# A change to a kernel

A Trainium2 kernel in raw Bass. Each change is traced through the code before it is run; then its result is given, and at the end why.

## The inputs

From the reference program:

~~~python
D_MODEL = 1024
BATCH = 1
SEQ = 512
DEPTH = 1
N_SUBLAYERS = 3
N_MOD = 3
D_FF = 2816
POOL_WINDOWS = (2, 4, 8, 16)
POOL_GROUPS = len(POOL_WINDOWS)
POOL_WIDTH = D_MODEL // 2
POOL_GROUP_DIM = POOL_WIDTH // POOL_GROUPS
N_HEADS = 8
QK_NOPE_DIM = 64
QK_ROPE_DIM = 32
V_HEAD_DIM = 64
QK_HEAD_DIM = QK_NOPE_DIM + QK_ROPE_DIM
Q_LORA_RANK = 384
KV_LORA_RANK = 256
MLA_WIDTH = N_HEADS * V_HEAD_DIM
ROPE_THETA = 10000.0
Q_BLOCK = 128
ATTN_SCALE = 1.0 / math.sqrt(QK_HEAD_DIM)
NORM_EPS = 1e-6
IN_SPLITS = (POOL_WIDTH, Q_LORA_RANK, KV_LORA_RANK, QK_ROPE_DIM, D_MODEL, D_MODEL)
IN_WIDTH = sum(IN_SPLITS)
kernel_name = "hybrid_pool_mla_macaron_adaln"
~~~

The reference program's inputs, by name, type and shape:

~~~text
x: float32 [1, 512, 1024]
c: float32 [1, 1024]
positions: int32 [1, 512]
w_ada: float32 [1, 1024, 9216]
b_ada: float32 [1, 9216]
norm_ffn1: float32 [1, 1024]
w_ffn1_in: float32 [1, 1024, 5632]
w_ffn1_out: float32 [1, 2816, 1024]
norm_mix: float32 [1, 1024]
w_in: float32 [1, 1024, 3232]
pool_grp: float32 [1, 4, 128, 128]
pool_scale: float32 [1, 512]
w_pool_proj: float32 [1, 512, 1024]
q_a_norm: float32 [1, 384]
w_q_up: float32 [1, 384, 768]
kv_a_norm: float32 [1, 256]
w_kv_up: float32 [1, 256, 1024]
q_norm_nope: float32 [1, 64]
q_norm_rope: float32 [1, 32]
k_norm_nope: float32 [1, 64]
k_norm_rope: float32 [1, 32]
w_mla_proj: float32 [1, 512, 1024]
w_out: float32 [1, 1024, 1024]
norm_ffn2: float32 [1, 1024]
w_ffn2_in: float32 [1, 1024, 5632]
w_ffn2_out: float32 [1, 2816, 1024]
~~~

## The kernel

This version passes the check below. Parts that the changes do not touch are left out, as marked.

~~~python
from contextlib import ExitStack
import concourse.bass as bass
from concourse import mybir
ALU = mybir.AluOpType
ACT = mybir.ActivationFunctionType
F32 = mybir.dt.float32
F32R = mybir.dt.float32r
AX_X = mybir.AxisListType.X
P = 128
D = 1024
S = 512
D_FF = 2816
EPS = 1e-6
KD = D // P
NF = D_FF // P
NFH = NF // 2
IN_ELEMS = 2 * KD * P
OUT_ELEMS = NFH * P
ADA_COLS = 512
ADA_GROUPS = 9 * D // ADA_COLS
ADA_START = 2 * D // ADA_COLS
# ... lines 22 to 32 left out
LAT = Q_RANK + KV_RANK + ROPE
# ... lines 34 to 36 left out
TOK = S // P
ATTN_SCALE = 1.0 / HEAD ** 0.5
LAT_COLS = [(0, 256), (256, 256), (512, 160)]
# ... lines 40 to 42 left out
LAT_AT, UPOOL_AT, KV_AT, Q_AT, PP_AT, GATE_AT, MLA_AT, WOUT_AT = 0, 3, 5, 6, 8, 10, 18, 20
# ... lines 44 to 47 left out
PS_AT = LG_AT + Q_TILES + KV_TILES
# ... lines 49 to 51 left out
def program(nc, x_t, c_t, gains, b_ada, w_ada, w_ffn_in, w_ffn_out, w_mix, mix_consts, positions, consts, out):
    ctx = ExitStack()
    with ctx:
        cursor = [16512]
        def place(name, shape, dt=F32, at=None):
            size = 4
            for n in shape[1:]:
                size *= n
            if at is None:
                at = cursor[0]
                cursor[0] += (size + 31) // 32 * 32
            assert at + size <= 229344, (name, at + size)
            return nc.alloc_sbuf_tensor_at(name, shape, dt, offset=at)
        def sem(name):
            return ctx.enter_context(nc.semaphore(name))
        x = place("x", [P, KD, S])
        h_hi = place("h_hi", [P, KD, S], F32R)
        h_lo = place("h_lo", [P, KD, S], F32R)
# ... lines 70 to 72 left out
        ident = place("ident", [P, P])
        ones = place("ones", [P, P])
        mod = place("mod", [P, 72])
# ... lines 76 to 78 left out
        c_act = place("c_act", [P, KD])
        gain_mod = place("gain_mod", [P, KD])
        out_gate = place("out_gate", [P, KD])
        var = place("var", [P, 4])
# ... lines 83 to 88 stand in the diff
        ssq = place("ssq", [P, S])
        ada_acc = place("ada_acc", [P, ADA_COLS])
        phase_at = cursor[0]
        silu_g = scaled[:, 0, :]
        prod = scaled[:, 1, :]
        square = scaled[:, 0, :]
        diag = h32[:, 0, :]
        ada_raw = place("ada_raw", [P, KD // 2, ADA_COLS], at=phase_at)
        act_at = phase_at + 4 * 4 * ADA_COLS
        ada_first = place("ada_first", [P, ADA_START, KD, ADA_COLS], at=act_at)
# ... lines 99 to 102 left out
        br_pool = place("br_pool", [P, KD, S], at=phase_at + 8 * kib)
# ... lines 104 to 106 left out
        lat = place("lat", [P, TOK, LAT], at=phase_at + 24 * kib)
# ... lines 108 to 122 left out
        tanh_mla = place("tanh_mla", [P, KD, S], at=phase_at + 80 * kib)
# ... lines 124 to 147 left out
        bank = [ctx.enter_context(nc.psum_tensor(f"bank{i}", [P, S], F32)) for i in range(8)]
        ADA_BANK, STAT_BANK = bank[6], bank[7]
# ... lines 150 to 152 left out
        ada_first_in = [sem(f"ada_first_in{i}") for i in range(ADA_START)]
        ada_in = [sem(f"ada_in{i}") for i in range(4)]
# ... lines 155 to 157 left out
        c_ready = sem("c_ready")
        ones_ready = sem("ones_ready")
        ada_step = sem("ada_step")
        ada_summed = sem("ada_summed")
# ... lines 162 to 168 stand in the diff
        small = sem("small")
        diag_ready = sem("diag_ready")
        rstd_wide = sem("rstd_wide")
# ... lines 172 to 178 stand in the diff
        act_hi_done = sem("act_hi_done")
        act_done = sem("act_done")
        out_ready = sem("out_ready")
        out_evac = sem("out_evac")
# ... lines 183 to 185 left out
        lat_ready = sem("lat_ready")
        lat_evac = sem("lat_evac")
        u_ready = sem("u_ready")
# ... lines 189 to 229 left out
        mla_ready = sem("mla_ready")
        merged_ready = sem("merged_ready")
# ... lines 232 to 241 stand in the diff
        @block.sync
        def _(sp):
            def load_w(src, slot, size, lo_count):
                if lo_count is not None:
                    sp.wait_ge(lo_done, lo_count)
# ... lines 247 to 253 stand in the diff
                    load_ada(group + s, 4 - 4 * s + kt)
            def ffn(f, after):
                n0 = FIRST_CHUNK[f]
                def up(i, last):
                    for s in range(2):
                        j = 2 * i + s
                        if last:
                            load_w(w_ffn_out[f, s], s, OUT_ELEMS, n0 + j + 1)
                        else:
                            load_w(w_ffn_in[f, j + 2], s, IN_ELEMS, n0 + j + 1)
# ... lines 264 to 268 left out
                def down(i, ada, last):
                    for s in range(4):
                        q = 4 * i + s
                        if last and s >= 2:
                            if after:
                                after(s - 2)
                        else:
                            load_w(w_ffn_out[f, q + 2], s % 2, OUT_ELEMS, n0 + NF + q + 1)
                        if ada and s in ada:
                            half_ada(ADA_START + NFH + i, s // 2)
                with sp.Fori(0, 2) as i:
                    down(i, (0, 2) if f == 0 else None, False)
                down(2, (0,) if f == 0 else None, False)
                down(3, None, True)
            sp.dma_start(x[:, :, :], x_t).then_inc(x_in, 16)
            sp.dma_start(c_raw[:, :], c_t).then_inc(const_in, 16)
            sp.dma_start(gain[:, :], gains).then_inc(const_in, 16)
            sp.dma_start(bias_ada[:, :], b_ada).then_inc(const_in, 16)
            sp.dma_start(ident[:, :], consts[:, 0:P]).then_inc(const_in, 16)
            for g in range(ADA_START):
                for half in range(2):
# ... lines 290 to 297 stand in the diff
                load_w(w_mix[k, :, 0:MIX_SIZES[k]], k % 2, MIX_SIZES[k], MIX_CHUNK + k - 1)
            ffn(0, mix_w)
            sp.wait_ge(stat_ready, 2)
            sp.dma_start(mixc[:, :], mix_consts).then_inc(mixc_in, 16)
            sp.dma_start(pos_int[:, :], positions).then_inc(mixc_in, 16)
            for k in range(2, GATE_AT):
                mix_w(k)
            with sp.Fori(GATE_AT // 2, len(MIX_SIZES) // 2) as i:
                for s in range(2):
                    load_w(w_mix[2 * i + s], s, SLOT, MIX_CHUNK + 2 * i + s - 1)
# ... lines 308 to 310 left out
            with sp.Fori(0, KD) as m:
                sp.wait_ge(out_evac, 2 * KD + m + 3)
                sp.dma_start(out[m], x[:, bass.ds(m, 1), :].rearrange("p a s -> p (a s)")).then_inc(stored, 16)
            sp.wait_ge(stored, 16 * KD)
        @block.tensor
        def _(pe):
            def product(dst, stationary, moving, start, stop):
                (a_hi, a_lo), (b_hi, b_lo) = stationary, moving
                nc.tensor.matmul(dst, a_hi, b_hi, start=start, stop=False)
                nc.tensor.matmul(dst, a_lo, b_hi, start=False, stop=False)
                return nc.tensor.matmul(dst, a_hi, b_lo, start=False, stop=stop)
            def w_tile(slot, t):
                cols = slice(t * P, (t + 1) * P)
                return w_hi[slot][:, cols], w_lo[slot][:, cols]
            def reduce_ada(group, acc_steps):
                pe.wait_ge(ada_step, acc_steps)
                pe.wait_ge(mod_ready, group)
                for c in range(4):
# ... lines 329 to 342 stand in the diff
                    for s in range(2):
                        j = 2 * i + s
                        pe.wait_ge(lo_done, n0 + j + 1)
# ... lines 346 to 354 stand in the diff
                        last.then_inc(pe_used, 1)
# ... lines 356 to 362 stand in the diff
                        for half in range(2):
                            pe.wait_ge(lo_done, n0 + NF + 2 * m + half + 1)
                            pe.wait_ge(act_done, NF * f + NFH * (half + 1))
                            for k in range(NFH):
                                last = product(bank[4 + mm][:, :], w_tile(half, k),
# ... lines 368 to 383 stand in the diff
                return slice(t * P, (t + 1) * P)
            def chunk(k):
                pe.wait_ge(lo_done, MIX_CHUNK + k + 1)
                return (MIX_CHUNK + k) % 2
            def w_cols(slot, a, n):
                return w_hi[slot][:, a:a + n], w_lo[slot][:, a:a + n]
# ... lines 390 to 415 stand in the diff
                    for t in range(TOK):
                        last = nc.tensor.transpose(bank[r][:, toks(t)], lat[:, t, ft * P:(ft + 1) * P], ident[:, :])
                    last.then_inc(lat_t_ready, 1)
                slot = chunk(KV_AT)
                pe.wait_ge(u_evac, 4)
                pe.wait_ge(lat_lo_done, Q_TILES + KV_TILES)
                for kv in range(2):
                    for t in range(TOK):
                        for k in range(KV_TILES):
                            last = product(bank[(5 + 4 * kv + t) % 8][:, :],
# ... lines 426 to 428 left out
                for c in range(2):
                    slot = chunk(Q_AT + c)
# ... lines 431 to 443 left out
                for m in range(KD):
                    if m % 4 == 0:
                        slot = chunk(PP_AT + m // 4)
# ... lines 447 to 506 left out
                for m in range(KD):
                    if m % 4 == 0:
                        slot = chunk(MLA_AT + m // 4)
                    if m < 2:
                        pe.wait_ge(tanh_done, 2 * HEADS - 1 + m)
                    for k in range(4):
                        if m == 0:
                            pe.wait_ge(attn_lo_done, k + 1)
                        last = product(bank[(4 + m) % 8][:, :], w_tile(slot, m % 4 * 4 + k),
                                       (attn_hi[:, k, :], attn_lo[:, k, :]), k == 0, k == 3)
                    last.then_inc(mla_ready, 1)
                pe.wait_ge(merged_ready, 2)
                for c in range(4):
# ... lines 520 to 536 stand in the diff
            norm(2)
            ffn(1)
        @block.scalar
        def _(act):
            def split(pair, slot, size, used=None):
                act.wait_ge(raw_in[slot], 16 * (pair + 1))
# ... lines 543 to 567 stand in the diff
            def mixer():
# ... lines 569 to 587 stand in the diff
                        .then_inc(msq_done, 1)
                act.wait_ge(mvar_ready, 1)
                nc.scalar.activation(mstd[:, 0:3 * TOK], mvar[:, 0:3 * TOK], ACT.Sqrt).then_inc(mstd_ready, 1)
# ... lines 591 to 594 left out
                nc.scalar.activation(sin[:, :, 0:16], angle[0][:, :, :], ACT.Sin, scale=-1.0).then_inc(trig_ready, 1)
# ... lines 596 to 616 left out
                def head_squares(qk, half, width):
                    act.wait_ge(msq_used, 4 - 2 * qk + half)
# ... lines 619 to 638 left out
                for g in range(POOL_TILES):
                    act.wait_ge(group_ready, g + 1)
                    nc.scalar.activation(group_hi[:, g, :], bank[(5 + g) % 8][:, :], ACT.Copy,
                                         scale=mixc[:, PS_AT + g:PS_AT + g + 1]).then_inc(group_hi_done, 1)
                mix_split(9)
                act.wait_ge(q_evac, 8)
                head_squares(0, 0, HEAD)
# ... lines 646 to 651 stand in the diff
                    act.wait_ge(proj_ready, m + 1)
                    copy(br_pool[:, m, :], bank[(1 + m) % 8][:, :], proj_evac)
                for h in range(HEADS):
                    act.wait_ge(qk_t_ready, 2 * h + 1)
                    copy(q_t[0:HEAD, h, :], bank[(1 + 2 * h) % 8][0:HEAD, :], q_t_evac)
                act.wait_ge(q_t_evac, HEADS)
                def head(i, s, half):
                    h = HEADS // 2 * half + 2 * i + s
                    copy(q_now[0:HEAD, :], q_t[0:HEAD, bass.ds(h, 1), :].rearrange("p a s -> p (a s)"), q_now_ready)
# ... lines 661 to 666 left out
                    def gate(g):
# ... lines 668 to 672 left out
                        nc.scalar.activation(dst, bank[4 + g][:, :], ACT.Tanh, scale=0.5).then_inc(tanh_done, 1)
# ... lines 674 to 678 left out
                for half in range(2):
                    with act.Fori(0, HEADS // 4) as i:
                        for s in range(2):
                            head(i, s, half)
                for f in range(4):
                    act.wait_ge(attn_t_ready, f + 1)
                    copy(attn_hi[:, f, :], bank[f][:, :], attn_hi_done)
                for m in range(KD):
                    if m % 4 == 0:
# ... lines 688 to 693 stand in the diff
                    else:
                        split(FIRST_CHUNK[1] // 2, 0, IN_ELEMS, (pe_used, FFN_USED[1] - 1))
# ... lines 696 to 702 stand in the diff
                    for s in range(2):
                        j = 2 * i + s
                        split((n0 + s + 1) // 2 + i, 1 - s, OUT_ELEMS if last and s else IN_ELEMS,
                              (pe_used, u0 + j) if not (first and f == 0 and s == 0) else None)
                        act.wait_ge(pe_used, u0 + j + 1)
                        act.wait_ge(gu_evac, NF * f + j + 2)
                        nc.scalar.activation(silu_g, bank[2 * s][:, :], ACT.Silu).then_inc(silu_done, 1)
                        act.wait_ge(gu_evac, NF * f + j + 3)
                        nc.scalar.activation(act_hi[f][:, bass.ds(j, 1), :], prod, ACT.Copy).then_inc(act_hi_done, 1)
                up(0, True, False)
# ... lines 713 to 718 stand in the diff
                        if not (last and s == 3):
                            split((n0 + NF + s + 1) // 2 + 2 * i, (s + 1) % 2, OUT_ELEMS, (pe_used, u0 + q))
                        elif after:
                            after()
                        if s % 2:
# ... lines 724 to 730 stand in the diff
            act.wait_ge(const_in, 64)
            nc.scalar.activation(c_act[:, :], c_raw[:, :], ACT.Silu).then_inc(c_ready, 1)
            act.wait_ge(x_in, 16)
            nc.scalar.activation(square, x[:, 0, :], ACT.Square).then_inc(sq_done, 1)
            with act.Fori(1, KD) as m:
                square_x(m, m)
            norm(0)
            split(0, 0, IN_ELEMS)
# ... lines 739 to 743 left out
        @block.vector
        def _(dve):
            links = [0]
            def link(ins):
                links[0] += 1
                ins.then_inc(small, 1)
                dve.wait_ge(small, links[0])
            def split(n, slot, size):
                dve.wait_ge(hi_done, n + 1)
# ... lines 753 to 772 stand in the diff
            def keep_mod(group):
                dve.wait_ge(ada_summed, group + 1)
# ... lines 775 to 787 stand in the diff
                    .then_inc(var_ready, 1)
# ... lines 789 to 797 stand in the diff
                    .then_inc(diag_ready, 1)
            def modulation(l):
                scale, gate = mod[:, 3 * KD * l + KD:3 * KD * l + 2 * KD], mod[:, 3 * KD * l + 2 * KD:3 * KD * (l + 1)]
                return scale, gate
            def modulated(l):
                scale, _ = modulation(l)
# ... lines 804 to 819 stand in the diff
                def tt(dst, a, b, op):
                    return nc.vector.tensor_tensor(dst, a, b, op)
# ... lines 822 to 825 left out
                def rsqrt(n):
                    r, w = mrstd[:, 0:n], mnewton[:, 0:n]
                    link(nc.vector.reciprocal(r, mstd[:, 0:n]))
                    link(tt(w, r, r, ALU.mult))
                    link(tt(w, w, mvar[:, 0:n], ALU.mult))
                    link(ts(w, w, -0.5, 1.5, ALU.mult, ALU.add))
# ... lines 832 to 838 stand in the diff
                        ALU.mult))
                for fn in range(2):
                    red = angle[fn][:, :, :]
                    link(ts(turns, ang, 1.0 / (2.0 * 3.141592653589793), 0.25 * fn, ALU.mult, ALU.add))
                    link(ts(turns, turns, MAGIC, MAGIC, ALU.add, ALU.subtract))
                    src = ang
                    for part in TWO_PI:
                        link(nc.vector.scalar_tensor_tensor(out=red, in0=turns, scalar=-part, in1=src,
                                                            op0=ALU.mult, op1=ALU.add))
# ... lines 848 to 880 left out
                def pool(g):
# ... lines 882 to 895 left out
                    nc.vector.scalar_tensor_tensor(out=window[g % 2][:, 0:S], in0=src[:, 16:16 + S],
                                                   scalar=1.0 / (2 << g), in1=u_pad[:, g, 16:16 + S],
                                                   op0=ALU.mult, op1=ALU.subtract).then_inc(pooled_ready, 1)
                def pooled_low(g):
                    dve.wait_ge(pooled_hi_done, g + 1)
                    tt(pooled_lo[:, g, :], window[g % 2][:, 0:S], pooled_hi[:, g, :].bitcast(F32),
                       ALU.subtract).then_inc(pooled_lo_done, 1)
                mix_split(5)
                for r in range(Q_TILES + KV_TILES):
                    ft = (r + Q_TILES) % (Q_TILES + KV_TILES)
                    dve.wait_ge(lat_hi_done, r + 1)
                    nc.vector.scalar_tensor_tensor(out=lat_lo[:, ft, :], in0=bank[r][:, :],
                                                   scalar=mixc[:, LG_AT + ft:LG_AT + ft + 1],
                                                   in1=lat_hi[:, ft, :].bitcast(F32), op0=ALU.mult,
                                                   op1=ALU.subtract).then_inc(lat_lo_done, 1)
# ... lines 911 to 925 left out
                for t in range(TOK):
                    tt(qk_tok[:, 1, t, :, NOPE:HEAD], a[:, t, :].unsqueeze(1).broadcast_to([P, HEADS, ROPE]),
                       b[:, t, :].unsqueeze(1).broadcast_to([P, HEADS, ROPE]), ALU.add).then_inc(k_rope_done, 1)
# ... lines 929 to 952 left out
                for g in range(POOL_TILES):
                    dve.wait_ge(group_hi_done, g + 1)
                    nc.vector.scalar_tensor_tensor(out=group_lo[:, g, :], in0=bank[(5 + g) % 8][:, :],
                                                   scalar=mixc[:, PS_AT + g:PS_AT + g + 1],
                                                   in1=group_hi[:, g, :].bitcast(F32), op0=ALU.mult,
                                                   op1=ALU.subtract).then_inc(group_lo_done, 1)
# ... lines 959 to 980 left out
                tt(k[:, :, 0:NOPE], k[:, :, 0:NOPE], gains_of(KG_AT, NOPE), ALU.mult).then_inc(qk_tok_ready, 1)
# ... lines 982 to 996 left out
                def head(i, s, half):
# ... lines 998 to 1002 left out
                    def gate(g):
                        if not half:
                            dve.wait_ge(tanh_done, 2 * h + g + 1)
                            part = br_pool[:, bass.ds(2 * (2 * i + s) + g, 1), :].rearrange("p a s -> p (a s)")
                            nc.vector.scalar_tensor_tensor(out=part, in0=scaled[:, g, :], scalar=1.0, in1=part,
                                                           op0=ALU.add, op1=ALU.mult).then_inc(gated, 1)
# ... lines 1009 to 1024 left out
                for half in range(2):
                    with dve.Fori(0, HEADS // 4) as i:
                        for s in range(2):
                            head(i, s, half)
                for f in range(4):
# ... lines 1030 to 1052 stand in the diff
                    else:
                        split(FIRST_CHUNK[1], 0, IN_ELEMS)
# ... lines 1055 to 1064 stand in the diff
                    for s in range(2):
                        j = 2 * i + s
                        split(n0 + j + 1, 1 - s, OUT_ELEMS if last and s else IN_ELEMS)
                        if f == 0:
                            add_ada(ADA_START + i, range(4 * s, 4 * s + 4))
                        if not (f == 0 and first and s == 0):
                            dve.wait_ge(act_done, NF * f + j)
                        dve.wait_ge(silu_done, NF * f + j + 1)
                        nc.vector.tensor_tensor(prod, silu_g, bank[2 * s + 1][:, :], ALU.mult).then_inc(gu_evac, 1)
                        dve.wait_ge(act_hi_done, NF * f + j + 1)
# ... lines 1075 to 1088 stand in the diff
                    for s in range(4):
                        q = NF + 4 * i + s
                        if not (last and s == 3):
# ... lines 1092 to 1097 stand in the diff
                            m = 2 * i + s // 2
                            dve.wait_ge(pe_used, u0 + q + 1)
                            xm = x[:, bass.ds(m, 1), :]
# ... lines 1101 to 1128 stand in the diff
            ffn(0, lambda: mix_split(0))
            norm(1)
            modulated(1)
            mixer()
# ... lines 1133 to 1138 stand in the diff
           w_mla_proj, w_out, norm_ffn2, w_ffn2_in, w_ffn2_out):
    import numpy as np
    import concourse.bacc as bacc
    from concourse.bass_utils import run_bass_kernel_spmd
    def cols(v):
        return np.asarray(v).reshape(-1, P).T
    ffn_in = [np.asarray(w)[0].reshape(KD, P, 2, NF, P).transpose(3, 1, 2, 0, 4).reshape(NF, P, IN_ELEMS)
              for w in (w_ffn1_in, w_ffn2_in)]
    ffn_out = [np.asarray(w)[0].reshape(2, NFH, P, KD, P).transpose(3, 0, 2, 1, 4).reshape(2 * KD, P, OUT_ELEMS)
               for w in (w_ffn1_out, w_ffn2_out)]
    w = np.asarray(w_in)[0]
    at = np.cumsum([0, 512, LAT, D, D])
# ... lines 1151 to 1153 left out
    def tiles(m, per_chunk):
        kt, mt = m.shape[0] // P, m.shape[1] // P
# ... lines 1156 to 1167 left out
    first = np.arange(1, 17)
# ... lines 1169 to 1194 left out
~~~

## The check

Each version is built for the chip and then run in the instruction-level simulator with its race detector on. The run must end, and the outputs must be finite and agree with the reference within bounds. A version can fail by a data race, a semaphore race, a deadlock, NaN or inf, wrong values, a read of memory that it has not written, or a refusal by the build. The simulator fills memory that was never written with NaN and refuses most reads of bytes that still belong to an earlier tile. The race detector takes semaphore waits and drains, with what follows from them, as order. Queue order serves between TensorE's matmuls and transposes, except in the row-tile case below; on another engine it does not order a compute instruction's write after an earlier compute instruction's read, whatever the distance. It also counts as data races, when nothing orders them, two engines on one PSUM bank and 32-partition quadrant, reads included; two matmuls from different row tiles of one tiling mode into one bank and quadrant; and two Pool instructions in which different Q7 cores both read or both write the same 16 partitions, the cores being counted from each operand's start partition. A wait on an engine's compute instruction covers its earlier compute instructions. Most reads of SBUF or PSUM bytes last written under another tensor's name are refused, padding included.

## Change 1, to the kernel above

~~~diff
--- before.py
+++ after.py
@@ -83,6 +83,7 @@
         std = place("std", [P, 4])
         rstd = place("rstd", [P, 4])
         newton = place("newton", [P, 4])
+        warm = place("warm", [P, 8])
         scaled_at = cursor[0]
         scaled = place("scaled", [P, 2, S])
         h32 = place("h32", [P, 2, S])
@@ -162,7 +163,6 @@
         mod_ready = sem("mod_ready")
         sq_done = sem("sq_done")
         sq_added = sem("sq_added")
-        ssq_clear = sem("ssq_clear")
         stat_ready = sem("stat_ready")
         var_ready = sem("var_ready")
         std_ready = sem("std_ready")
@@ -172,7 +172,7 @@
         scaled_ready = sem("scaled_ready")
         h32_ready = sem("h32_ready")
         h_hi_ready = sem("h_hi_ready")
-        h_ready = sem("h_ready")
+        h_ready = [sem("h_ready_even"), sem("h_ready_odd")]
         gu_ready = sem("gu_ready")
         silu_done = sem("silu_done")
         gu_evac = sem("gu_evac")
@@ -232,10 +232,11 @@
         merged_hi_done = sem("merged_hi_done")
         merged_lo_done = sem("merged_lo_done")
         gated = sem("gated")
+        mla_gated = sem("mla_gated")
         inv_done = sem("inv_done")
         k_rope_done = sem("k_rope_done")
         block = ctx.enter_context(nc.Block())
-        chunk_used = ([(lat_ready, 2 * c + 2) for c in range(3)] + [(u_ready, 2 * c + 2) for c in range(2)]
+        chunk_used = ([(lat_ready, TOK * (c + 1)) for c in range(3)] + [(u_ready, 2 * c + 2) for c in range(2)]
                       + [(kv_ready, 8), (q_ready, 4), (group_ready, 4)] + [(proj_ready, 4 * c + 4) for c in range(2)]
                       + [(gate_ready, 2 * c + 2) for c in range(HEADS)] + [(mla_ready, 4 * c + 4) for c in range(2)]
                       + [(pe_used, FFN_CHUNKS + c + 1) for c in range(4)])
@@ -247,7 +248,7 @@
                 sp.dma_start(w_raw[slot][:, 0:size], src).then_inc(raw_in[slot], 16)
             def load_ada(group, kt, wait=True):
                 if wait:
-                    sp.wait_ge(ada_step, 8 * group + kt - 3)
+                    sp.wait_ge(ada_step, 8 * (group - ADA_START) + kt - 3)
                 sp.dma_start(ada_raw[:, kt % 4, :], w_ada[group, kt]).then_inc(ada_in[kt % 4], 16)
             def half_ada(group, s):
                 for kt in range(4):
@@ -290,8 +291,8 @@
                     kts = slice(4 * half, 4 * half + 4)
                     sp.dma_start(ada_first[:, g, kts, :], w_ada[g, kts].rearrange("k p c -> p k c"))\
                         .then_inc(ada_first_in[g], 16)
-            for s in range(2):
-                load_w(w_ffn_in[0, s], s, IN_ELEMS, None)
+                if g >= ADA_START - 2:
+                    load_w(w_ffn_in[0, g % 2], g % 2, IN_ELEMS, None)
             for kt in range(4):
                 load_ada(ADA_START, kt, False)
             def mix_w(k):
@@ -329,14 +330,27 @@
                     last = nc.tensor.matmul(ADA_BANK[:, bass.ds(4 * group + c, 1)], ada_acc[:, c * P:(c + 1) * P],
                                             ones[:, 0:1], start=True, stop=True)
                 last.then_inc(ada_summed, 1)
+            def first_ada(group):
+                pe.wait_ge(ada_first_in[group], 32)
+                if group:
+                    pe.wait_ge(mod_ready, group)
+                for c in range(4):
+                    for kt in range(KD):
+                        last = nc.tensor.matmul(ADA_BANK[:, 4 * group + c:4 * group + c + 1],
+                                                ada_first[:, group, kt, c * P:(c + 1) * P], c_act[:, kt:kt + 1],
+                                                start=kt == 0, stop=kt == KD - 1)
+                last.then_inc(ada_summed, 1)
             def norm(l):
-                pe.wait_ge(sq_added, KD * (l + 1))
+                pe.wait_ge(sq_added, (KD - 1) * (l + 1))
+                pe.wait_ge(sq_done, KD * (l + 1))
                 for t in range(4):
-                    last = nc.tensor.matmul(STAT_BANK[:, t:t + 1], ssq[:, t * P:(t + 1) * P], ones[:, 0:1],
-                                            start=True, stop=True)
+                    cols = slice(t * P, (t + 1) * P)
+                    nc.tensor.matmul(STAT_BANK[:, t:t + 1], ssq[:, cols], ones[:, 0:1], start=True, stop=False)
+                    last = nc.tensor.matmul(STAT_BANK[:, t:t + 1], square[:, cols], ones[:, 0:1],
+                                            start=False, stop=True)
                 last.then_inc(stat_ready, 1)
                 pe.wait_ge(diag_ready, l + 1)
-                nc.tensor.matmul(bank[4][:, :], ones[:, :], diag, start=True, stop=True).then_inc(rstd_wide, 1)
+                nc.tensor.matmul(bank[0][:, :], ones[:, :], diag, start=True, stop=True).then_inc(rstd_wide, 1)
             def ffn(f):
                 n0 = FIRST_CHUNK[f]
                 def up(i, first):
@@ -346,9 +360,9 @@
                         pe.wait_ge(gu_evac, NF * f + j + 1)
                         for k in range(KD):
                             if first and s == 0:
-                                pe.wait_ge(h_ready, KD * 2 * f + k + 1)
-                            if f == 0 and s == 1 and k == KD // 2:
-                                reduce_ada(ADA_START + i, 8 * (ADA_START + i) + 8)
+                                pe.wait_ge(h_ready[k % 2], KD * f + k // 2 + 1)
+                            if f == 0 and not first and s == 0 and k == KD // 2:
+                                reduce_ada(ADA_START + i - 1, 8 * i)
                             for gu in range(2):
                                 last = product(bank[2 * s + gu][:, :], w_tile(s, gu * KD + k),
                                                (h_hi[:, k, :], h_lo[:, k, :]), k == 0, k == KD - 1)
@@ -356,7 +370,7 @@
                 up(0, True)
                 with pe.Fori(1, NFH) as i:
                     up(i, False)
-                def down(i, ada):
+                def down(i):
                     for mm in range(2):
                         m = 2 * i + mm
                         pe.wait_ge(out_evac, KD * 2 * f + m + 1)
@@ -368,16 +382,10 @@
                                                (act_hi[f][:, half * NFH + k, :], act_lo[f][:, half * NFH + k, :]),
                                                half + k == 0, half * k == NFH - 1)
                             last.then_inc(pe_used, 1)
-                        if mm and ada:
-                            g = ADA_START + NFH + i
-                            reduce_ada(g, 8 * g + 8)
-                if f == 0:
-                    with pe.Fori(0, 3) as i:
-                        down(i, True)
-                    down(3, False)
-                else:
-                    with pe.Fori(0, 4) as i:
-                        down(i, False)
+                            if f == 0 and mm == 0 and half == 0:
+                                reduce_ada(ADA_START + NFH + i - 1, 8 * (NFH + i))
+                with pe.Fori(0, 4) as i:
+                    down(i)
             def h_pair(k, cols=slice(0, S)):
                 return h_hi[:, k, cols], h_lo[:, k, cols]
             def toks(t):
@@ -390,26 +398,27 @@
             def mixer():
                 for cg, (_, n) in enumerate(LAT_COLS):
                     slot = chunk(LAT_AT + cg)
-                    for t in range(TOK):
-                        r = 2 * cg + t // 2
-                        if r >= 4 and t % 2 == 0:
-                            pe.wait_ge(lat_evac, r - 3)
-                        for k in range(KD):
-                            if cg == 0 and t == 0:
-                                pe.wait_ge(h_ready, KD + k + 1)
-                            last = product(bank[r % 4][:, t % 2 * n:(t % 2 + 1) * n], h_pair(k, toks(t)),
-                                           w_cols(slot, k * n, n), k == 0, k == KD - 1)
-                        if t % 2:
+                    order = ([(t, k) for k in range(KD) for t in range(TOK)] if cg == 0
+                             else [(t, k) for t in range(TOK) for k in range(KD)])
+                    for t, k in order:
+                        if cg == 0 and t == 0:
+                            pe.wait_ge(h_ready[k % 2], KD // 2 + k // 2 + 1)
+                        if cg == 2 and k == 0:
+                            pe.wait_ge(lat_evac, t + 1)
+                        last = product(bank[(4 * cg + t) % 8][:, 0:n], h_pair(k, toks(t)),
+                                       w_cols(slot, k * n, n), k == 0, k == KD - 1)
+                        if k == KD - 1:
                             last.then_inc(lat_ready, 1)
                 for c in range(2):
                     slot = chunk(UPOOL_AT + c)
                     for g in range(2):
+                        pe.wait_ge(lat_evac, TOK + 2 * c + g + 1)
                         for k in range(KD):
                             last = product(bank[4 + 2 * c + g][:, :], w_tile(slot, g * KD + k), h_pair(k),
                                            k == 0, k == KD - 1)
                         last.then_inc(u_ready, 1)
                 pe.wait_ge(latn_ready, 1)
-                pe.wait_ge(lat_evac, 6)
+                pe.wait_ge(lat_evac, 3 * TOK)
                 pe.wait_ge(u_evac, 1)
                 for r in range(Q_TILES + KV_TILES):
                     ft = (r + Q_TILES) % (Q_TILES + KV_TILES)
@@ -520,17 +529,19 @@
                     slot = chunk(WOUT_AT + c)
                     for g in range(2):
                         m = 2 * c + g
-                        pe.wait_ge(out_evac, KD + m + 1)
+                        if m >= 4:
+                            pe.wait_ge(out_evac, KD + m - 1)
                         for k in range(KD):
                             if m == 0:
                                 pe.wait_ge(merged_lo_done, k + 1)
-                            last = product(bank[4 + g][:, :], w_tile(slot, g * KD + k), h_pair(k),
+                            last = product(bank[4 + m % 4][:, :], w_tile(slot, g * KD + k), h_pair(k),
                                            k == 0, k == KD - 1)
                     last.then_inc(pe_used, 1)
             pe.wait_ge(ones_ready, 1)
             norm(0)
+            pe.wait_ge(c_ready, 1)
             for g in range(ADA_START):
-                reduce_ada(g, 8 * g + 8)
+                first_ada(g)
             ffn(0)
             norm(1)
             mixer()
@@ -543,25 +554,21 @@
                 if used:
                     act.wait_ge(*used)
                 nc.scalar.activation(w_hi[slot][:, 0:size], w_raw[slot][:, 0:size], ACT.Copy).then_inc(hi_done, 1)
+            def load_table(n, func):
+                nc.scalar.activation(warm[:, n:n + 1], ident[:, 0:1], func)
             def square_x(m, count):
                 act.wait_ge(sq_added, count)
                 nc.scalar.activation(square, x[:, bass.ds(m, 1), :], ACT.Square).then_inc(sq_done, 1)
             def norm(l):
                 act.wait_ge(var_ready, l + 1)
                 nc.scalar.activation(std[:, :], var[:, :], ACT.Sqrt).then_inc(std_ready, 1)
+                load_table(2 + l, (ACT.Silu, ACT.Sqrt, ACT.Silu)[l])
                 shift = 3 * KD * l
-                for m in range(KD + 1):
-                    if m < KD:
-                        act.wait_ge(scaled_ready, KD * l + m + 1)
-                        if m >= 2:
-                            act.wait_ge(h_ready, KD * l + m - 1)
-                        nc.scalar.activation(h32[:, m % 2, :], scaled[:, m % 2, :], ACT.Identity,
-                                             scale=gain_mod[:, m:m + 1], bias=mod[:, shift + m:shift + m + 1])\
-                            .then_inc(h32_ready, 1)
-                    if m:
-                        act.wait_ge(h32_ready, KD * l + m)
-                        nc.scalar.activation(h_hi[:, m - 1, :], h32[:, (m - 1) % 2, :], ACT.Copy)\
-                            .then_inc(h_hi_ready, 1)
+                for m in range(KD):
+                    act.wait_ge(scaled_ready, KD * l + m + 1)
+                    nc.scalar.activation(h_hi[:, m, :], scaled[:, m % 2, :], ACT.Identity,
+                                         scale=gain_mod[:, m:m + 1], bias=mod[:, shift + m:shift + m + 1])\
+                        .then_inc(h_hi_ready, 1)
             def mix_split(k):
                 used = chunk_used[k - 2] if k >= 2 else (pe_used, FFN_CHUNKS - 1 + k)
                 split((MIX_CHUNK + k) // 2, k % 2, MIX_SIZES[k], used)
@@ -569,19 +576,19 @@
                 def copy(dst, src, done):
                     nc.scalar.activation(dst, src, ACT.Copy).then_inc(done, 1)
                 def lat_out(r):
-                    cg, (at, n) = r // 2, LAT_COLS[r // 2]
+                    at, n = LAT_COLS[r // TOK]
                     act.wait_ge(lat_ready, r + 1)
-                    copy(lat[:, r % 2 * 2:r % 2 * 2 + 2, at:at + n],
-                         bank[r % 4][:, 0:2 * n].rearrange("p (t n) -> p t n", t=2), lat_evac)
+                    copy(lat[:, r % TOK, at:at + n], bank[r % 8][:, 0:n], lat_evac)
                 def u_out(g):
                     act.wait_ge(u_ready, g + 1)
                     copy(u_pad[:, g, 16:16 + S], bank[4 + g][:, :], u_evac)
                 for c in range(3):
                     mix_split(c + 1)
-                    lat_out(2 * c)
-                    lat_out(2 * c + 1)
-                act.wait_ge(h_ready, 2 * KD)
-                act.wait_ge(lat_evac, 6)
+                    for t in range(TOK):
+                        lat_out(TOK * c + t)
+                act.wait_ge(h_ready[0], KD)
+                act.wait_ge(h_ready[1], KD)
+                act.wait_ge(lat_evac, 3 * TOK)
                 for r in range(2):
                     act.wait_ge(msq_used, r)
                     nc.scalar.activation(squares[:, :, 0:LAT], lat[:, 2 * r:2 * r + 2, :], ACT.Square)\
@@ -646,6 +653,7 @@
                 head_squares(0, 1, HEAD)
                 act.wait_ge(mvar_ready, 2)
                 nc.scalar.activation(mstd[:, :], mvar[:, :], ACT.Sqrt).then_inc(mstd_ready, 1)
+                load_table(6, ACT.Exp)
                 for m in range(KD):
                     if m == 4:
                         mix_split(10)
@@ -688,6 +696,7 @@
                         mix_split(19 + m // 4)
                     act.wait_ge(merged_ready, m + 1)
                     copy(h_hi[:, m, :], h32[:, m % 2, :], merged_hi_done)
+                load_table(7, ACT.Sqrt)
                 for c in range(4):
                     if c < 3:
                         mix_split(21 + c)
@@ -696,7 +705,7 @@
                     for g in range(2):
                         m = 2 * c + g
                         act.wait_ge(out_evac, KD + m + 3)
-                        square_x(m, 2 * KD + m)
+                        square_x(m, 2 * (KD - 1) + m)
             def ffn(f, after):
                 n0, u0 = FIRST_CHUNK[f], FFN_USED[f]
                 def up(i, first, last):
@@ -713,6 +722,8 @@
                 with act.Fori(1, NFH - 1) as i:
                     up(i, False, False)
                 up(NFH - 1, False, True)
+                if f == 0:
+                    load_table(0, ACT.Sqrt)
                 def down(i, last):
                     for s in range(4):
                         q = NF + 4 * i + s
@@ -724,7 +735,7 @@
                             m = 2 * i + s // 2
                             act.wait_ge(out_evac, KD * 2 * f + m + 3)
                             if f == 0:
-                                square_x(m, KD + m)
+                                square_x(m, KD - 1 + m)
                 with act.Fori(0, 3) as i:
                     down(i, False)
                 down(3, True)
@@ -753,20 +764,15 @@
                 nc.vector.tensor_tensor(w_lo[slot][:, 0:size], w_raw[slot][:, 0:size],
                                         w_hi[slot][:, 0:size].bitcast(F32), ALU.subtract).then_inc(lo_done, 1)
             def add_ada(group, kts):
-                early = isinstance(group, int) and group < ADA_START
-                if early:
-                    dve.wait_ge(ada_first_in[group], 32)
                 for kt in kts:
-                    if not early:
-                        dve.wait_ge(ada_in[kt % 4], 16 * (2 * (group - ADA_START) + kt // 4 + 1))
-                    raw = ada_first[:, group, kt, :] if early else ada_raw[:, kt % 4, :]
+                    dve.wait_ge(ada_in[kt % 4], 16 * (2 * (group - ADA_START) + kt // 4 + 1))
+                    raw = ada_raw[:, kt % 4, :]
                     if kt == 0:
-                        if not early or group:
-                            dve.wait_ge(ada_summed, group)
+                        dve.wait_ge(ada_summed, group)
                         nc.vector.tensor_scalar(ada_acc[:, :], raw, c_act[:, 0:1], None, ALU.mult)\
                             .then_inc(ada_step, 1)
                     else:
-                        dve.wait_ge(ada_step, 8 * group + kt)
+                        dve.wait_ge(ada_step, 8 * (group - ADA_START) + kt)
                         nc.vector.scalar_tensor_tensor(out=ada_acc[:, :], in0=raw,
                                                        scalar=c_act[:, kt:kt + 1], in1=ada_acc[:, :],
                                                        op0=ALU.mult, op1=ALU.add).then_inc(ada_step, 1)
@@ -775,13 +781,6 @@
                 cols = bass.ds(4 * group, 4)
                 nc.vector.tensor_tensor(mod[:, cols], ADA_BANK[:, cols], bias_ada[:, cols], ALU.add)\
                     .then_inc(mod_ready, 1)
-            def clear_ssq():
-                nc.vector.memset(ssq[:, :], 0.0).then_inc(ssq_clear, 1)
-            def add_square(count, wait=True):
-                dve.wait_ge(sq_done, count + 1)
-                if wait:
-                    dve.wait_ge(sq_added, count)
-                nc.vector.tensor_tensor(ssq[:, :], ssq[:, :], square, ALU.add).then_inc(sq_added, 1)
             def norm(l):
                 dve.wait_ge(stat_ready, l + 1)
                 nc.vector.tensor_scalar(var[:, :], STAT_BANK[:, 0:4], 1.0 / D, EPS, ALU.mult, ALU.add)\
@@ -789,9 +788,10 @@
                 dve.wait_ge(std_ready, l + 1)
                 link(nc.vector.reciprocal(rstd[:, :], std[:, :]))
                 link(nc.vector.tensor_tensor(newton[:, :], rstd[:, :], rstd[:, :], ALU.mult))
-                link(nc.vector.tensor_tensor(newton[:, :], newton[:, :], var[:, :], ALU.mult))
-                link(nc.vector.tensor_scalar(newton[:, :], newton[:, :], -0.5, 1.5, ALU.mult, ALU.add))
-                link(nc.vector.tensor_tensor(rstd[:, :], rstd[:, :], newton[:, :], ALU.mult))
+                link(nc.vector.scalar_tensor_tensor(out=newton[:, :], in0=newton[:, :], scalar=-0.5, in1=var[:, :],
+                                                    op0=ALU.mult, op1=ALU.mult))
+                link(nc.vector.scalar_tensor_tensor(out=rstd[:, :], in0=newton[:, :], scalar=1.5, in1=rstd[:, :],
+                                                    op0=ALU.add, op1=ALU.mult))
                 nc.vector.tensor_tensor(diag.rearrange("p (t q) -> p t q", t=4),
                                         ident[:, :].unsqueeze(1).broadcast_to([P, 4, P]),
                                         rstd[:, :].unsqueeze(2).broadcast_to([P, 4, P]), ALU.mult)\
@@ -804,16 +804,27 @@
                 link(nc.vector.scalar_tensor_tensor(out=gain_mod[:, :], in0=scale, scalar=1.0,
                                                     in1=gain[:, KD * l:KD * (l + 1)], op0=ALU.add, op1=ALU.mult))
                 dve.wait_ge(rstd_wide, l + 1)
+                shift = 3 * KD * l
                 for m in range(KD + 1):
                     if m < KD:
                         if m >= 2:
+                            dve.wait_ge(h_hi_ready, KD * l + m - 1)
                             dve.wait_ge(h32_ready, KD * l + m - 1)
-                        nc.vector.tensor_tensor(scaled[:, m % 2, :], x[:, m, :], bank[4][:, :], ALU.mult)\
+                        nc.vector.tensor_tensor(scaled[:, m % 2, :], x[:, m, :], bank[0][:, :], ALU.mult)\
                             .then_inc(scaled_ready, 1)
                     if m:
-                        dve.wait_ge(h_hi_ready, KD * l + m)
-                        nc.vector.tensor_tensor(h_lo[:, m - 1, :], h32[:, (m - 1) % 2, :],
-                                                h_hi[:, m - 1, :].bitcast(F32), ALU.subtract).then_inc(h_ready, 1)
+                        n = m - 1
+                        dve.wait_ge(scaled_ready, KD * l + n + 1)
+                        if n >= 2:
+                            dve.wait_ge(h_ready[n % 2], KD // 2 * l + n // 2)
+                        nc.vector.tensor_scalar(h32[:, n % 2, :], scaled[:, n % 2, :], gain_mod[:, n:n + 1],
+                                                mod[:, shift + n:shift + n + 1], ALU.mult, ALU.add)\
+                            .then_inc(h32_ready, 1)
+                        if n % 2 == 0:
+                            dve.wait_ge(h32_ready, KD * l + n + 1)
+                            dve.wait_ge(h_hi_ready, KD * l + n + 1)
+                            nc.vector.tensor_tensor(h_lo[:, n, :], h32[:, n % 2, :], h_hi[:, n, :].bitcast(F32),
+                                                    ALU.subtract).then_inc(h_ready[0], 1)
             def mix_split(k):
                 split(MIX_CHUNK + k, k % 2, MIX_SIZES[k])
             def mixer():
@@ -832,7 +843,8 @@
                     link(tt(r, r, w, ALU.mult))
                 mix_split(1)
                 dve.wait_ge(mixc_in, 32)
-                dve.wait_ge(h_ready, 2 * KD)
+                dve.wait_ge(h_ready[0], KD)
+                dve.wait_ge(h_ready[1], KD)
                 pos, ang, turns = mnewton[:, 0:TOK], angle[2][:, :, :], angle[3][:, :, :]
                 link(nc.vector.tensor_copy(pos, pos_int[:, :]))
                 link(tt(ang, wide(pos, 16), mixc[:, FREQ_AT:FREQ_AT + 16].unsqueeze(1).broadcast_to([P, TOK, 16]),
@@ -1030,23 +1042,23 @@
                     dve.wait_ge(attn_hi_done, f + 1)
                     tt(attn_lo[:, f, :], bank[f][:, :], attn_hi[:, f, :].bitcast(F32), ALU.subtract)\
                         .then_inc(attn_lo_done, 1)
-                link(nc.vector.memset(ssq[:, :], 0.0))
                 _, gate_cols = modulation(1)
                 link(nc.vector.tensor_scalar(out_gate[:, :], gate_cols, 0.5, None, ALU.mult))
-                dve.wait_ge(gated, KD)
+                def merged_low(m):
+                    dve.wait_ge(merged_hi_done, m + 1)
+                    tt(h_lo[:, m, :], h32[:, m % 2, :], h_hi[:, m, :].bitcast(F32), ALU.subtract)\
+                        .then_inc(merged_lo_done, 1)
                 for m in range(KD):
                     if m % 4 == 0:
                         mix_split(19 + m // 4)
                     dve.wait_ge(mla_ready, m + 1)
                     dve.wait_ge(tanh_done, 2 * HEADS)
-                    link(nc.vector.scalar_tensor_tensor(out=tanh_mla[:, m, :], in0=tanh_mla[:, m, :], scalar=1.0,
-                                                        in1=bank[(4 + m) % 8][:, :], op0=ALU.add, op1=ALU.mult))
-                    if m >= 2:
-                        dve.wait_ge(merged_hi_done, m - 1)
-                    tt(h32[:, m % 2, :], tanh_mla[:, m, :], br_pool[:, m, :], ALU.add).then_inc(merged_ready, 1)
-                    dve.wait_ge(merged_hi_done, m + 1)
-                    tt(h_lo[:, m, :], h32[:, m % 2, :], h_hi[:, m, :].bitcast(F32), ALU.subtract)\
-                        .then_inc(merged_lo_done, 1)
+                    nc.vector.scalar_tensor_tensor(out=tanh_mla[:, m, :], in0=tanh_mla[:, m, :], scalar=1.0,
+                                                   in1=bank[(4 + m) % 8][:, :], op0=ALU.add, op1=ALU.mult)\
+                        .then_inc(mla_gated, 1)
+                    if m:
+                        merged_low(m - 1)
+                merged_low(KD - 1)
                 for c in range(4):
                     if c < 3:
                         mix_split(21 + c)
@@ -1055,10 +1067,9 @@
                     for g in range(2):
                         m = 2 * c + g
                         dve.wait_ge(pe_used, FFN_CHUNKS + c + 1)
-                        nc.vector.scalar_tensor_tensor(out=x[:, m, :], in0=bank[4 + g][:, :],
+                        nc.vector.scalar_tensor_tensor(out=x[:, m, :], in0=bank[4 + m % 4][:, :],
                                                        scalar=out_gate[:, m:m + 1], in1=x[:, m, :],
                                                        op0=ALU.mult, op1=ALU.add).then_inc(out_evac, 1)
-                        add_square(2 * KD + m)
             def ffn(f, after):
                 n0, u0 = FIRST_CHUNK[f], FFN_USED[f]
                 def up(i, first, last):
@@ -1075,14 +1086,12 @@
                         nc.vector.tensor_tensor(act_lo[f][:, bass.ds(j, 1), :], prod.unsqueeze(1),
                                                 act_hi[f][:, bass.ds(j, 1), :].bitcast(F32), ALU.subtract)\
                             .then_inc(act_done, 1)
-                        if f == 0 and s:
-                            keep_mod(ADA_START + i)
+                        if f == 0 and s == 0 and not first:
+                            keep_mod(ADA_START + i - 1)
                 up(0, True, False)
                 with dve.Fori(1, NFH - 1) as i:
                     up(i, False, False)
                 up(NFH - 1, False, True)
-                if f == 0:
-                    clear_ssq()
                 _, gate = modulation(2 * f)
                 link(nc.vector.tensor_scalar(out_gate[:, :], gate, 0.5, None, ALU.mult))
                 def down(i, last):
@@ -1092,6 +1101,8 @@
                             split(n0 + q + 1, (s + 1) % 2, OUT_ELEMS)
                         elif after:
                             after()
+                        if f == 0 and s == 0:
+                            keep_mod(ADA_START + NFH + i - 1)
                         if f == 0 and not last and s % 2 == 0:
                             add_ada(ADA_START + NFH + i, range(2 * s, 2 * s + 4))
                         if s % 2:
@@ -1101,28 +1112,16 @@
                             nc.vector.scalar_tensor_tensor(out=xm, in0=bank[4 + s // 2][:, :].unsqueeze(1),
                                                            scalar=out_gate[:, bass.ds(m, 1)], in1=xm,
                                                            op0=ALU.mult, op1=ALU.add).then_inc(out_evac, 1)
-                            if f == 0:
-                                add_square(KD + m)
-                        if f == 0 and not last and s == 3:
-                            keep_mod(ADA_START + NFH + i)
                 with dve.Fori(0, 3) as i:
                     down(i, False)
                 down(3, True)
             nc.vector.memset(ones[:, :], 1.0).then_inc(ones_ready, 1)
             nc.vector.memset(rstd[:, :], 0.0).then_inc(gu_evac, 2)
-            link(nc.vector.memset(ssq[:, :], 0.0))
             nc.vector.memset(newton[:, :], 0.0).then_inc(out_evac, 2)
-            add_square(0, False)
-            with dve.Fori(1, KD) as m:
-                add_square(m)
             dve.wait_ge(const_in, 64)
             norm(0)
-            dve.wait_ge(c_ready, 1)
-            add_ada(0, range(8))
-            for g in range(1, ADA_START):
-                keep_mod(g - 1)
-                add_ada(g, range(8))
-            keep_mod(ADA_START - 1)
+            for g in range(ADA_START):
+                keep_mod(g)
             dve.wait_ge(mod_ready, ADA_START)
             modulated(0)
             split(0, 0, IN_ELEMS)
@@ -1133,6 +1132,34 @@
             norm(2)
             modulated(2)
             ffn(1, None)
+        @block.gpsimd
+        def _(pool):
+            def squares_up(l):
+                pool.wait_ge(sq_done, KD * l + 1)
+                nc.gpsimd.tensor_copy(ssq[:, :], square).then_inc(sq_added, 1)
+                with pool.Fori(1, KD - 1) as m:
+                    pool.wait_ge(sq_done, m + (KD * l + 1))
+                    pool.wait_ge(sq_added, m + (KD - 1) * l)
+                    nc.gpsimd.tensor_tensor(ssq[:, :], ssq[:, :], square, ALU.add).then_inc(sq_added, 1)
+            def norm(l):
+                for m in range(1, KD, 2):
+                    pool.wait_ge(h32_ready, KD * l + m + 1)
+                    pool.wait_ge(h_hi_ready, KD * l + m + 1)
+                    nc.gpsimd.tensor_tensor(h_lo[:, m, :], h32[:, m % 2, :], h_hi[:, m, :].bitcast(F32),
+                                            ALU.subtract).then_inc(h_ready[1], 1)
+            squares_up(0)
+            norm(0)
+            squares_up(1)
+            norm(1)
+            pool.wait_ge(gated, KD)
+            for m in range(KD):
+                pool.wait_ge(mla_gated, m + 1)
+                if m >= 2:
+                    pool.wait_ge(merged_lo_done, m - 1)
+                nc.gpsimd.tensor_tensor(h32[:, m % 2, :], tanh_mla[:, m, :], br_pool[:, m, :], ALU.add)\
+                    .then_inc(merged_ready, 1)
+            squares_up(2)
+            norm(2)
 def kernel(x, c, positions, w_ada, b_ada, norm_ffn1, w_ffn1_in, w_ffn1_out,
            norm_mix, w_in, pool_grp, pool_scale, w_pool_proj, q_a_norm, w_q_up,
            kv_a_norm, w_kv_up, q_norm_nope, q_norm_rope, k_norm_nope, k_norm_rope,
~~~

### Trace

1. The diff, hunk by hunk:
- `warm` [P,8] is placed before `scaled`. Semaphore `ssq_clear` goes, `h_ready` becomes two semaphores, and `mla_gated` is added. `chunk_used` counts TOK lat increments per chunk.
- SP: `load_ada` waits relative to ADA_START, and the weight loads are interleaved with the first ada loads.
- PE: `first_ada` writes bank 6. `norm` adds `square` to the `ssq` sums in bank 7, and the broadcast rstd moves from `bank[4]` to `bank[0]`. `reduce_ada` moves one trip later. Mixer lat tiles use `bank[(4 * cg + t) % 8]`, and w_out uses `bank[4 + m % 4]`.
- ACT: `load_table` is added, `h_hi` is written straight from `scaled`, and the lat evacuation and square counts change.
- DVE: the early ada work and the square sums go, Newton is fused, `h32` and the even `h_lo` are made here, and the merge is split.
- Pool: square sums, odd `h_lo`, and the merged add.

2. Space. `warm` is 32 bytes. Lines 70 to 72, 76 to 78 and 99 to 147 are partly left out, so the total cannot be formed. `phase_at` moves by 32 and every `at=` place moves with it.

3. `load_table` reads `ident[:, 0:1]`. ACT has passed `const_in` 64, so those bytes are loaded. The columns of `warm` used (0, 2, 3, 4, 6, 7) are distinct and nothing reads them, so there is no conflict.

4. First ada groups. ADA_START is 4. PE waits `ada_first_in[group]` 32, which is two DMAs of 16, and `c_ready` before reading `c_act`. Could DVE read bank 6 during a write? PE waits `mod_ready` group before group g, and `keep_mod(g)` waits `ada_summed` g+1, so the two alternate. In bank 6 each column starts at kt 0 and finishes at kt 7 before the next start, so the cleared written bits harm nothing.

5. Late ada groups. Up trip i=1 reduces group 4 with `ada_step` 8, which came from DVE trip 0. DVE trip 1 `add_ada(5)` waits `ada_summed` 5, supplied by PE trip 1, s=0, k=4. That PE point needs only the earlier `lo_done`, `ada_step` 8 and `mod_ready` 4. Trip 10 reduces group 13. Down trip 0 reduces 14 at 88 steps, and trip 3 reduces 17 at 112, which equals 88+24. No cycle appears.
SP: group 4, kt=4 waits `ada_step` 1, the consumption of that slot's first load. Group 5, kt=0 waits 5, the consumption of kt=4 in the same slot.

6. Squares, l=0. ACT m=1 waits `sq_added` 1, Pool's copy. Pool's Fori runs m=1..6, so `sq_added` ends at 7. ACT m=7 waits 7, and PE waits 7 and `sq_done` 8. The last square stays in `scaled[:, 0, :]` until PE has read it, since DVE overwrites it only after `stat_ready`. For l=1, ACT m=0 waits `sq_added` 7 and m=7 waits 14. These counts meet. The STAT_BANK pair start/accumulate runs per column, and later starts clear bits only, not data.

7. Newton. newton = (r² × −0.5) × var, then (newton + 1.5) × r, each one linked. The value equals the old formula.

8. `h32`, n=2: DVE waits `h_ready[0]` at 4l+1 before overwriting slot 0. At n=3 it waits `h_ready[1]` at 4l+1, which is Pool's read of slot 1. `scaled` at m=2 waits `h_hi_ready` and `h32_ready` at 8l+1, covering both readers. `diag` is `h32[:, 0, :]`, and DVE passes `rstd_wide` before writing slot 0. These accesses are ordered.

9. The broadcast rstd in bank 0. DVE reads it for every m from 0 to 7: `nc.vector.tensor_tensor(scaled[:, m % 2, :], x[:, m, :], bank[0][:, :], ALU.mult)`. Does PE write bank 0 too early in `ffn(0)`? There `up(0, True)` targets banks 0 and 1 first, with `gu_evac` already met at 2 and `h_ready[0]` met after n=0. But PE first takes `pe.wait_ge(lo_done, n0 + j + 1)`, and chunk 0's `lo_done` comes from `split(0, 0, IN_ELEMS)`, which DVE issues after `modulated(0)`. That wait covers all eight reads, so this place closes.

10. Does the same closure hold in the mixer? PE runs `norm(1)` then `mixer()`. `chunk(LAT_AT + 0)` waits `lo_done` MIX_CHUNK + 1. That increment comes from `ffn(0, lambda: mix_split(0))`, which DVE runs in the last down trip, before `norm(1)` and `modulated(1)`. It covers none of the reads in `modulated(1)`.
The remaining wait is `pe.wait_ge(h_ready[k % 2], KD // 2 + k // 2 + 1)`. At t=0, k=0 this is `h_ready[0]` ≥ 5. Norm 0 left `h_ready[0]` at 4 (n=0, 2, 4, 6), and norm 1's n=0 makes 5.

11. The DVE sequence for l=1: m=0 reads bank 0; m=1 reads bank 0, then makes h32[0] and `h_lo[:, 0, :]` and increments `h_ready[0]` to 5; m=2 then reads bank 0 again, and so on to m=7. PE, released at 5, issues the product into `bank[(4 * 0 + 0) % 8]`, which is `bank[0][:, 0:256]`, all 128 partitions, start set. Could the later k waits shield m=2? They come after the k=0 products. Does the lat evacuation help? It waits only for cg == 2.
So PE's write of bank 0 and DVE's reads for m=2..7 have no order between them. The old code kept the broadcast in bank 4 while lat tiles used banks 0 to 3. The Trainium skill's page on PSUM says a TensorE write and a VectorE access on the same bank and quadrant at once raise a collision. Besides, `start=True` overwrites rstd that DVE still needs.

12. Remaining places. Lat cg 1 uses banks 4 to 7, and u waits `lat_evac` 5..8 for the same banks. The merged add waits `gated`, `mla_gated` and `merged_lo_done`. w_out from m=4 waits `out_evac` 11 and up, the evacuation of m−4 counting the initial two. In norm 2, `ffn(1)` waits a `lo_done` whose DVE `split(FIRST_CHUNK[1], 0, IN_ELEMS)` stands in the mixer, before `modulated(2)`. So bank 0 is exposed there as well, at `h_ready[0]` ≥ 9.

13. Weighing. The race of steps 10 and 11 is met first, in the mixer's first lat products. It holds on any schedule because no wait joins the accesses. Wrong values would follow from the same overlap, but the detector should report the bank 0 conflict first. The forecast is a data race.

Verdict before the run: it fails with a data race (chance of passing: 4 in 100).

### Result

The version failed with a data race.

~~~text
PsumBankConflict: PSUM bank conflict (core 0): PE WRITE(bank0) and the earlier DVE READ(bank0) both use PSUM bank 0, partitions 0-31, and nothing orders them: the earlier instruction is DVE instruction #264 and engine PE is only synchronized with DVE instructions through #263.
Prior Instruction I-4321 : DVE TensorTensor wait:S[h32_ready]>=9 out=[dt.float32@scaled_72_set:[[1024, 128], [1, 512]]] in=[dt.float32@x_49_set+1024:[[4096, 128], [1, 512]], dt.float32@bank0_set:[[512, 128], [1, 512]]] op=AluOpType.mult  update:S[scaled_ready]++1
Current Instruction I-1216 :  PE Matmult wait:S[h_ready_even]>=5 out=[dt.float32@bank0_set:[[512, 128], [1, 256]]] in=[dt.float32r@w_hi0_54_set:[[2048, 128], [1, 256]], dt.float32r@h_hi_50_set:[[4096, 128], [1, 128]]] start_tensor_calc=True stop_tensor_calc=False tile_size=(128, 128) tile_position=(0, 0) 
~~~

## Trying a fix

Steps 10 and 11 found it: `h_ready_even` >= 5 releases PE's `bank0` product while DVE still reads the broadcast there (`h32_ready` >= 9 marks m=2). Step 12's `ffn(1)` exposure is the same slip. Bank 4 has no such early writer, so both uses go there.

~~~diff
--- before.py
+++ after.py
@@ -351,5 +351,5 @@
                 last.then_inc(stat_ready, 1)
                 pe.wait_ge(diag_ready, l + 1)
-                nc.tensor.matmul(bank[0][:, :], ones[:, :], diag, start=True, stop=True).then_inc(rstd_wide, 1)
+                nc.tensor.matmul(bank[4][:, :], ones[:, :], diag, start=True, stop=True).then_inc(rstd_wide, 1)
             def ffn(f):
                 n0 = FIRST_CHUNK[f]
@@ -811,5 +811,5 @@
                             dve.wait_ge(h_hi_ready, KD * l + m - 1)
                             dve.wait_ge(h32_ready, KD * l + m - 1)
-                        nc.vector.tensor_tensor(scaled[:, m % 2, :], x[:, m, :], bank[0][:, :], ALU.mult)\
+                        nc.vector.tensor_tensor(scaled[:, m % 2, :], x[:, m, :], bank[4][:, :], ALU.mult)\
                             .then_inc(scaled_ready, 1)
                     if m:
~~~

Bank 4 is next written by lat group cg 1, whose `lo_done` comes from DVE's `mix_split(1)` after `modulated(1)`, and in each ffn by `down`, behind `act_done`. The broadcast write follows DVE's earlier bank 4 reads through `diag_ready`. No count or space changes. The open risk is a fault in the later mixer, the Pool merge or norm 2, which this run never reached; their printed counts meet, so a pass is likely. Chance of passing: 86 in 100.

The patched version passed the check.

The run confirms that bank 4 ends the bank 0 conflict and that the later mixer, the Pool merge and norm 2 pass the check as well; the patched version was not run on a chip. The patch cures the fault and adds no wait. It gives up one part of the change, the move of the broadcast to bank 0. Both printed uses are mended, which also closes the place in `ffn(1)`, though no run tested that alone.

## Why change 1 failed

The rule is in the check's text and on the Trainium skill's PSUM page: two engines on one bank and quadrant need an order. The original kernel was protected by its layout, with the broadcast in bank 4 and the first lat tiles in `bank[r % 4]`.

A chip would be harmed: `start=True` overwrites rstd that DVE still needs, and the PSUM page reports collisions with wrong data (not run).

The trace in hindsight. Steps 10 and 11 decided it, and they hold. Step 5's "needs only" is incomplete: PE's up trip 1 also waits `gu_evac` 3, which DVE's trip 0 supplies, so its finding of no cycle stands. Step 12's second exposure recounts correctly: in `ffn(1)`, `lo_done` comes from a split before `modulated(2)`, `gu_evac` needs 23 and already stands at 24, and `h_ready[0]` reaches 9 at n=0. The first conflict stopped the failing version before that place. The patched version does not have it. Its pass also bears out, for the check, the findings on square counts, ada order and Pool's parts. The space sum in step 2 rested on left-out lines and was left open.

To carry over. When a broadcast operand moves to another PSUM bank, find the next access to that bank by another engine, here a matmul's write, and check that its waits cover the last read of the operand, not only the first per-tile ready signal. Repeat this for each place that uses the shared helper, since a wait that covers it in one sublayer may be issued too early in the next.
